# A change to a kernel

A Trainium2 kernel in raw Bass. Each change is traced through the code before it is run; then its result is given, and at the end why.

## The inputs

From the reference program:

~~~python
D_MODEL = 1024
BATCH = 1
SEQ = 256
DEPTH = 2
N_EVEN = (DEPTH + 1) // 2
N_ODD = DEPTH // 2
HEAD_DIM = 64
ATT_HEADS = D_MODEL // (2 * HEAD_DIM)
ATT_WIDTH = ATT_HEADS * HEAD_DIM
ROPE_DIM = HEAD_DIM // 4
ROPE_THETA = 500000.0
DILATED_BRANCHES = ((128, 1), (512, 4), (2048, 16))
ATT_BLOCK = 128
NEG_INF = -1e30
SSM_WIDTH = D_MODEL - ATT_WIDTH
SSM_GROUP = 16
SSM_GROUPS = SSM_WIDTH // SSM_GROUP
SSM_STATE = 64
EVEN_IN = 3 * ATT_WIDTH + SSM_WIDTH
LRU_WIDTH = D_MODEL
LRU_BLOCKS = 4
LRU_BLOCK_DIM = LRU_WIDTH // LRU_BLOCKS
CONV_WIDTH = 4
RG_C = 8.0
FFN_HIDDEN = -(-8 * D_MODEL // (3 * 256)) * 256
NORM_EPS = 1e-6
GRID_W = 64
ROPE_THETA_2 = 10000.0
Q_BLOCK = 128
EPS = 1e-6
N_MIXERS = 2
N_MEM = 256
MEM_HEADS = 4
MEM_HEAD_DIM = 128
MEM_W = MEM_HEADS * MEM_HEAD_DIM
MLA_HEADS = 8
MLA_Q_RANK = 384
MLA_KV_RANK = 256
MLA_NOPE = 128
MLA_ROPE = 64
MLA_V = 128
MLA_IN_W = MLA_Q_RANK + MLA_KV_RANK + MLA_ROPE
GQA_HEADS = 8
GQA_KV_HEADS = 2
GQA_HEAD_DIM = 128
def setup_inputs(seed=0):
    out = dict(first_inputs(seed))
    for name, value in second_inputs(seed + 1).items():
        if name != "x":
            out[name + "_2"] = value
    return out
def setup_inputs(seed=0):
    import zlib
    import numpy as np
    out = dict(_drawn_inputs(seed))
    spreads = {}
    factors = {'s5_a_re': 8.0,
     'rg_conv_b': 2.902,
     'rg_b_r': 8.0,
     'rg_b_i': 8.0,
     'mem_norm_2': 8.0,
     'norm_mix_2': 6.133,
     'memq_norm_2': 8.0,
     'memk_norm_2': 8.0,
     'mla_q_a_norm_2': 8.0,
     'mla_kv_a_norm_2': 8.0,
     'mla_q_norm_2': 8.0,
     'mla_k_norm_2': 8.0,
     'gqa_q_norm_2': 8.0,
     'gqa_k_norm_2': 8.0}
    for name, (base, spread) in spreads.items():
        noise = np.random.default_rng([zlib.crc32(name.encode()), seed]).standard_normal(out[name].shape)
        drawn = base * np.exp(spread * noise) if base else spread * noise
        out[name] = __import__('jax').numpy.asarray(drawn.astype(out[name].dtype))
    for name, factor in factors.items():
        out[name] = (out[name] * factor).astype(out[name].dtype)
    return out
~~~

## The kernel

This version passes the check below. Parts that the changes do not touch are left out, as marked.

~~~python
import numpy as np
import concourse.bass as bass
from concourse import mybir
from collections import namedtuple
from contextlib import ExitStack
F = 2816
CH = 2048
NR = 3
NW = 3
FAST = (2, 4, 6, 8)
NF = len(FAST)
SETS = (3, 6, 9)
NS = 2 * len(SETS)
BANKS = ((0, 1), (6, 7), (4, 5), (0, 2), (1, 3), (6, 7), (2, 4), (3, 5), (0, 1), (6, 4), (7, 5))
# ... lines 15 to 23 left out
def ffn_chunks(gate, up, uo, down, lead):
# ... lines 25 to 36 left out
    for ci in range(11):
        k = 2 * ci
        if ci in FAST:
# ... lines 40 to 94 left out
def pack(inputs, order):
    out = np.zeros((len(order), 128, CH), np.float32)
    for n, pieces in enumerate(order):
        at = 0
# ... lines 99 to 158 left out
    cs, sn = [], []
# ... lines 160 to 178 left out
def numbered(names):
    return {n: i + 1 for i, n in enumerate(names.split())}
# ... lines 181 to 192 left out
SIGNALS = """w0 w1 w2 hi lo used
    c_c c_id c_x0 c_x1 c_p c_i c_t c_B c_C c_m c_S c_bc c_tb c_gr c_mem c_o0 c_o1
    warm fills half fin turn hthi htlo x yg sq var rs hi2 rowsq hsq
    th an fold yhi ylo
# ... lines 197 to 199 left out
    sa sf sfh sr tr thi tlo tu ms eo cb gr gs gsh gsl qa qt qc cu c7 cv j1 j2 n1h n1l neg added0 added1
# ... lines 201 to 213 left out
def program(nc, A, PLAN, NCH):
# ... lines 215 to 223 left out
    with top:
        S = Signals(*[top.enter_context(nc.semaphore("s_" + n)) for n in SIGNALS.split()])
# ... lines 226 to 252 left out
        RAW = sb("RAW", [128, NR, CH])
# ... lines 254 to 369 left out
        def ydst(f, k):
            return (YAh, YAl, k) if k < 12 else (FB[f][0], FB[f][1], k - 12)
# ... lines 372 to 379 left out
        def fold_n(f, g):
            return 11 * f + g + 1
        FAST_AT = [2 * a + j for a in SETS for j in (0, 1)] + [22 + ci for ci in FAST]
        FASTS = {PLAN[FFNS[f]][i]: len(FAST_AT) * f + n for f in range(4) for n, i in enumerate(FAST_AT)}
# ... lines 384 to 394 left out
        def set_n(f, a):
            return len(SETS) * f + SETS.index(a)
# ... lines 397 to 401 left out
        def rests_ready(e, c):
            if c in ADDS:
                e.wait_ge((S.added0, S.added1)[ADDS.index(c)], 16)
# ... lines 405 to 420 left out
        def pe(e):
# ... lines 422 to 532 left out
            def rows_mm(cs, per, nkt, N, src, banks, before=None, hook=None, off=0, keep=None, at=None):
                k = 0
                for ci, c in enumerate(cs):
# ... lines 536 to 551 left out
            def fast_chunk(f, ci, c):
                i, m = FAST.index(ci), FASTS[c]
                hi, lo, j = ydst(f, 2 * ci)
# ... lines 555 to 561 left out
                def half_sum():
                    e.wait_ge(S.tlo, 4 * m + 2)
                    if i == 0:
                        e.wait_ge(S.ylo, fold_n(f, 10))
# ... lines 566 to 584 left out
            def set_mm(f, a, cs, folds):
                n, m0 = set_n(f, a), 4 * FASTS[cs[0]]
                C11, C21 = BANKS[a]
# ... lines 588 to 594 left out
                    return HTh[:, k, ts], HTl[:, k, ts]
                def sum_of(i, q):
                    w = slice(128 * q, 128 * q + 128)
                    return GSh[:, i, w], GSl[:, i, w]
                def add(b, x, w, start=False, stop=False):
                    return mm3(PS[:, b, :], *x, *w, start, stop, not (start or stop))
                def T(i, j, ready):
                    e.wait_ge(S.tlo, m0 + ready)
                    return set_t(f, a, i, j)
                def rows(c, k, t, half, b):
                    o = (k % 2) * 1024 + half * 512
                    return product(c, PS[:, b, :], (HTh, HTl), k, t, slice(o, o + 512), False, k == 7, True)
                def bank_free(b):
                    for g in in_bank(a, b):
                        e.wait_ge(S.ylo, fold_n(f, g))
                rests_ready(e, cs[0])
                bank_free(C11)
                add(C11, Y(0, 0, 0), W(0, 1), start=True)
                rests_ready(e, cs[1])
                add(C11, Y(1, 0, 0), W(1, 1), stop=True).then_inc(S.qa, 1)
                e.wait_ge(S.gsl, 2 * f + 2)
                bank_free(C12)
                add(C12, sum_of(0, 2), T(0, 0, 1), start=True).then_inc(S.qt, 1)
                add(C12, sum_of(1, 2), T(1, 0, 3), stop=True).then_inc(S.qt, 1)
                e.wait_ge(S.cu, n + 1)
                add(C22, sum_of(0, 1), T(0, 1, 2)).then_inc(S.qt, 1)
                add(C22, sum_of(1, 1), T(1, 1, 4)).then_inc(S.qt, 1)
                add(C11, Y(0, 1, 0), W(0, 2))
                add(C11, Y(1, 1, 0), W(1, 2))
                e.wait_ge(S.j1, n + 1)
                add(C22, sum_of(0, 0), T(0, 0, 5))
                add(C22, sum_of(1, 0), T(1, 0, 6)).then_inc(S.qc, 1)
                e.wait_ge(S.n1l, n + 1)
                for t, b in enumerate((C11, C21)):
                    for k in (4, 5):
                        rows(cs[2], k, t, 0, b)
                e.wait_ge(S.cv, n + 1)
                add(C12, sum_of(0, 3), W(0, 3)).then_inc(S.used, 1)
                add(C12, sum_of(1, 3), W(1, 3)).then_inc(S.used, 1)
                add(C21, Y(0, 1, 1), T(0, 1, 7))
                add(C21, Y(1, 1, 1), T(1, 1, 8))
                e.wait_ge(S.j2, n + 1)
                rests_ready(e, cs[2])
                for t, b in enumerate((C12, C22)):
                    for k in (4, 5):
                        tk = rows(cs[2], k, t, 1, b)
                tk.then_inc(S.used, 1)
                folds()
                rests_ready(e, cs[3])
                for t in range(2):
                    for k in (6, 7):
                        for half in range(2):
                            tk = rows(cs[3], k, t, half, BANKS[a + half][t])
                tk.then_inc(S.used, 1)
            def wide_mm(cs, ed, src_of, before, behind=None, at=0, f=None):
                n, fast = len(cs), f is not None
                def both(c, k, t):
                    hi, lo, j = src_of(k)
                    for half in range(2):
                        o = (k % 2) * 1024 + half * 512
                        tk = product(c, PS[:, 2 * t + half, :], (hi, lo), j, t, slice(o, o + 512), k == 0,
                                     k == 2 * n - 1 or fast and t == 1 and half == 1 and k == 2 * FAST[-1] - 1, fast and k > 2 * FAST[-1])
                    return tk
                for ci, c in enumerate(cs[:-2]):
                    if c in FASTS:
                        before(ci)
                        fast_chunk(f, ci, c)
                        continue
                    rests_ready(e, c)
                    before(ci)
                    for t in range(2):
                        for k in (2 * ci, 2 * ci + 1):
                            tk = both(c, k, t)
                    tk.then_inc(S.used, 1)
                    if ci == at and behind:
                        behind()
                for t in range(2 if ed < 8 else 1):
                    for i in range(4):
                        c = cs[n - 2 + i // 2]
                        if t == 0 and i % 2 == 0:
                            rests_ready(e, c)
                            before(n - 2 + i // 2)
                        if f is not None and i == 0:
                            e.wait_ge(S.cb, 8 * f + 4 * t + 4)
                        if t == 1 and i == 3 and ed < 8:
                            turn(ed, 0)
                        tk = both(c, 2 * n - 4 + i, t)
                        if t == 0 and i == 3:
                            tk.then_inc(S.half, 1)
                        if t == 1 and i % 2:
                            tk.then_inc(S.used, 1)
                if ed == 8:
                    e.wait_ge(S.cb, 8 * f + 8)
                    last_rows(cs, src_of)
# ... lines 689 to 700 left out
            def ffn(f, ed):
                cs = PLAN[FFNS[f]]
                AN = FB[f][4]
                def fold(g):
                    b = FOLD_BANK[g]
                    for h in in_bank(g, b):
                        e.wait_ge(S.ylo, fold_n(f, h))
                    for t in range(2):
                        e.wait_ge(S.an, gt_n(f, g, t))
                        for j in range(2):
                            o = j * 256 + t * 128
                            tk = transp(PS[:, b, o:o + 128], AN[:, g % 2, t, 128 * j:128 * j + 128])
                    tk.then_inc(S.fold, 1)
                def free(g, b):
                    for h in in_bank(g, b):
                        e.wait_ge(S.ylo, fold_n(f, h))
                    for h, t in [(h, BANKS[h].index(b)) for h in range(g) if b in BANKS[h]][-1:]:
                        e.wait_ge(S.an, gt_n(f, h, t))
                def group(g, folds=None):
                    for n, c in enumerate(cs[2 * g:2 * g + 2]):
                        if n and folds:
                            folds()
                        rests_ready(e, c)
                        for t, b in enumerate(BANKS[g]):
                            if n == 0:
                                free(g, b)
                            for k in range(4 * n, 4 * n + 4):
                                w = slice(512 * (k % 4), 512 * (k % 4) + 512)
                                tk = product(c, PS[:, b, :], (HTh, HTl), k, t, w, k == 0, k == 7)
                        tk.then_inc(S.used, 1)
                def two_folds(g):
                    fold(g)
                    fold(g + 1)
                edge_mm(cs[0:2], 4, 512, BANKS[0], ed)
                group(1)
                group(2, lambda: two_folds(0))
                set_mm(f, 3, cs[6:10], lambda: fold(2))
                group(5, lambda: two_folds(3))
                set_mm(f, 6, cs[12:16], lambda: fold(5))
# ... lines 740 to 746 stand in the diff
                    for q in range(4):
                        tk = transp(PS[:, 6 + ri, 128 * q:128 * q + 128], AB[:, ri, 4 * q:4 * q + 4, :].rearrange("p j c -> p (j c)"))
                tk.then_inc(S.bet, 1)
            def direct_terms():
                e.wait_ge(S.pd, PD["CF"])
                e.wait_ge(S.bbe, 2)
                for q in range(4):
                    for ri in range(2):
                        for j in range(4):
                            tk = e.matmul(PS[32 * j:32 * j + 32, 6, 32 * q:32 * q + 32], BS[:, ri, 4 * q + j, :], CFo[:, ri, 4 * q + j, :],
                                          start=q == 0 and ri == 0, stop=q == 3 and ri == 1)
                tk.then_inc(S.k0p, 1)
            def b_u(q):
                if q:
                    e.wait_ge(S.bread, q)
                for half in range(2):
                    if half:
                        e.wait_ge(S.bhalf, q + 1)
                    for par, B in enumerate((BBe, BB)):
                        for ri in range(2):
                            for j in (2 * half, 2 * half + 1):
                                rows, o = slice(32 * j, 32 * j + 32), 256 * half + 128 * ri
                                tk = e.matmul(PS[:, 4 + j % 2, o:o + 128], B[rows, ri, q, :], uT[rows, q, par:256:2],
                                              start=half == 0 and par == 0 and ri == 0, stop=half == 1 and par == 1 and ri == 1)
                    tk.then_inc(S.bu if half else S.bhalf, 1)
            def c_h(q):
# ... lines 773 to 777 left out
                for j in range(4):
                    rows = slice(32 * j, 32 * j + 32)
                    e.matmul(PS[rows, b, 0:128], K0[rows, q, :], uT[rows, q, 0:256:2], start=True, stop=False)
                if q == 0:
                    e.wait_ge(S.pp, PP["CF"])
                for n, i in enumerate((0, 3, 1, 2)):
# ... lines 784 to 856 left out
            def attention_ahead(base, heads, P, PT, Y, ready, fill, pvfree, tfree=None):
                def products(h):
# ... lines 859 to 862 left out
                    for t in range(2):
                        for i, (q, k) in enumerate(parts):
# ... lines 865 to 972 left out
            wide_mm(PLAN["ev_out"], 1, lambda k: (YAh, YAl, EV_OUT[k // 2] + k % 2), ev_ready, ev_behind)
# ... lines 974 to 994 left out
            def first(fn):
# ... lines 996 to 1018 left out
            rows_mm(PLAN["mem01"], 4, 8, 512, MT, (2, 3), first(lambda t: e.wait_ge(S.tg, 3 + t)))
            rows_mm(PLAN["od2"], 4, 8, 512, HT, (0, 1), first(lambda t: e.wait_ge(S.kz, 1 + t)),
                    at={1: [lambda: gain_turn(KZ, "memk0", (4, 5), lambda jp: e.wait_ge(S.tg, 5 + jp))]})
            rows_mm(PLAN["od3"], 4, 8, 512, HT, (6, 7), first(lambda t: e.wait_ge(S.tg, 7 + t)), at={1: [lambda: od_turn(2)]})
            wide_mm(PLAN["od_out"], 3, lambda k: (YAh, YAl, k), out_ready, lambda: od_turn(3))
            ffn(1, 3)
            def c_turn(ks, b):
                for i, k in enumerate(ks):
# ... lines 1027 to 1112 left out
            wide_mm(PLAN["out0"], 5, lambda k: (YAh, YAl, OUT0[k // 2] + k % 2), lambda ci: e.wait_ge(S.ol, 3 + ci), lambda: finish2(8))
# ... lines 1114 to 1143 left out
            wide_mm(PLAN["out1"], 7, lambda k: (YAh, YAl, k), lambda ci: e.wait_ge(S.ol, 9 + ci), lambda: finish3(8))
            ffn(3, 7)
        def act(e):
            n_split = [1]
            def split_hi(c, w=slice(0, CH)):
                e.activation(WH[:, c % NW, w], RAW[:, c % NR, w], ACT.Copy).then_inc(S.hi, 1)
            def feed(c, ed=0):
                while n_split[0] <= min(c + NW, NCH - 1):
                    n = n_split[0]
                    e.wait_ge((S.w0, S.w1, S.w2)[n % NR], 16 * ((n - 1) // NR + 1))
                    if n >= NW:
                        e.wait_ge(S.used, n - NW + 1)
                    if n in ADDS:
                        e.activation(WL[:, n % NW, :], RAW[:, n % NR, :], ACT.Copy, scale=-1.0).then_inc(S.neg, 1)
                    if ed:
                        e.activation(WH[:, n % NW, 0:1024], RAW[:, n % NR, 0:1024], ACT.Copy).then_inc(S.hi2, 1)
# ... lines 1160 to 1197 left out
            def rows_mm(cs, hook=None, last=True):
                for ci, c in enumerate(cs):
# ... lines 1200 to 1203 left out
            def sums_hi(c):
                m = FASTS[c]
                e.wait_ge(S.used, c - 1)
                for q, n in enumerate(T_ORDER):
                    e.wait_ge(S.tr, 4 * m + (2, 3, 3, 4)[q])
                    copy(TSh[:, n, :], TR_[:, n, :]).then_inc(S.thi, 1)
            def wide_mm(cs, ed, behind=None, after=(), at=0, f=None):
                post = 1 <= ed <= 4
                for ci, c in enumerate(cs[:-2]):
                    if ci == at and behind:
                        behind()
                    if f is not None and ci + 1 == FAST[-1]:
                        e.wait_ge(S.ms, 3 * f + 1)
                        copy(FB[f][5][:, 0, :], PS[:, 5, :]).then_inc(S.eo, 1)
                    feed(c)
                    if f is not None and ci + 2 in FAST:
                        sums_hi(cs[ci + 2])
                    if ci < len(after):
                        after[ci]()
                if post:
                    e.wait_ge(S.half, ed)
                    post_squares(ed, 0)
                feed(cs[-2], ed if ed < 8 else 0)
                def second(j):
                    if post and j == 0:
                        e.wait_ge(S.used, cs[-1] + 1)
                        post_squares(ed, 1)
                if ed < 8:
                    turn(ed, 0, second)
            def ffn(f, ed):
# ... lines 1234 to 1244 left out
                def kept(g):
                    e.wait_ge(S.fold, fold_n(f, g))
                    copy(SR[:, g % 2, 384:512], PS[:, FOLD_BANK[g], 128:256]).then_inc(S.sa, 1)
                def fold(g):
                    hi, lo, j = ydst(f, 2 * g)
                    if g in FAST:
                        n = FAST.index(g)
                        kept(g)
                        e.wait_ge(S.sr, 3 * (NF * f + n) + 3)
                        copy(hi[:, j:j + 2, :], pair(FOLD_BANK[g])).then_inc(S.yhi, 1)
                        copy(FB[f][6][:, n, :], SR[:, g % 2, 0:384]).then_inc(S.sfh, 1)
                        return
                    e.wait_ge(S.fold, fold_n(f, g))
                    copy(hi[:, j:j + 2, :], pair(FOLD_BANK[g])).then_inc(S.yhi, 1)
# ... lines 1259 to 1262 left out
                def group(g, *folds):
                    feed(cs[2 * g])
                    feed(cs[2 * g + 1])
                    for g_ in folds:
                        fold(g_)
                    tanh(g)
                def set_hi(a, i):
                    m0 = 4 * FASTS[cs[2 * a]]
                    e.wait_ge(S.used, cs[2 * a - 2 + i])
                    for j in range(2):
                        e.wait_ge(S.tr, m0 + 2 * i + j + 1)
                        copy(set_t(f, a, i, j)[0], TR_[:, 2 * i + j, :]).then_inc(S.thi, 1)
                def late_hi(a, i, j):
                    m0 = 4 * FASTS[cs[2 * a]]
                    e.wait_ge(S.tr, m0 + 5 + 2 * i + j)
                    e.wait_ge(S.qt, 4 * set_n(f, a) + 1 + i + 2 * j)
                    copy(set_t(f, a, i, j)[0], TR_[:, 2 * i + j, :]).then_inc(S.thi, 1)
                def half_of(c, i):
                    n = c + NW
                    if i == 0:
                        assert n_split[0] == n
                        e.wait_ge((S.w0, S.w1, S.w2)[n % NR], 16 * ((n - 1) // NR + 1))
                        e.wait_ge(S.used, c + 1)
                    copy(halves(WH, n, NW, i), halves(RAW, n, NR, i)).then_inc(S.hi if i else S.n1h, 1)
                    n_split[0] = n + i
                def column_set(a, *folds):
                    n = set_n(f, a)
                    C11, C12, C22 = BANKS[a][0], *BANKS[a + 1]
                    half_of(cs[2 * a - 1], 0)
                    e.wait_ge(S.qa, n + 1)
# ... lines 1293 to 1312 stand in the diff
                    feed(cs[2 * a + 3])
                def two_folds(g):
                    fold(g)
                    fold(g + 1)
                edge_mm(cs[0:2], ed)
                tanh(0)
                forms()
                feed(cs[1])
                feed(cs[2])
# ... lines 1322 to 1347 stand in the diff
                    if n:
                        e.wait_ge(S.hsq, n0 + nh * n)
                    for i in range(nh):
                        at = SO[name] + nh * n + i
                        squares(JK[:, d * i:d * i + d], z[:, d * i:d * i + d], d, st[:, at:at + 1]).then_inc(S.hsq, 1)
            def all_squares(out, src, d):
                e.activation(out, src, ACT.Square, scale=d ** -0.5).then_inc(S.hsq, 1)
            def evac(banks, dst, sem, n=512, scaled=True):
                for t in range(2):
                    copy(dst[:, t, 0:n], PS[:, banks[t], 0:n], st[:, 2 + t:3 + t] if scaled else 1.0).then_inc(sem, 1)
            def gain_turn(name, dst, gain, bks, tiles=4):
                for jp in range(tiles // 2):
                    e.wait_ge(S.gturn, GT[name] + jp + 1)
                    copy(dst(2 * jp), pair(bks[jp]), gain).then_inc(S.gout, 1)
            def mem_hi(i):
                for j in range(4):
                    e.wait_ge(S.mt, 4 * i + j + 1)
                    for k in (2 * j, 2 * j + 1):
                        hi, _, kk = mem_tile(i, k)
                        tk = copy(hi[:, kk, :], PS[:, MEM_BANKS[i][j], 256 * (k % 2):256 * (k % 2) + 256], col("mem_norm_2", k))
                    tk.then_inc(S.mhi, 1)
            def mem_squares(i):
                for t in range(2):
                    if t:
                        e.wait_ge(S.msq, 2 * i + 1)
                    squares(JK[:, :], MN[:, t, :], 1024, st[:, 16 + t:17 + t]).then_inc(S.msq, 1)
# ... lines 1374 to 1404 left out
            e.wait_ge(S.w1, 16)
# ... lines 1406 to 1531 left out
            wide_mm(PLAN["ev_out"], 1, lambda: attn_out(2, 7, 2), (gated,))
# ... lines 1533 to 1637 left out
            wide_mm(PLAN["od_out"], 3, last_heads)
            ffn(1, 3)
            def c_turn(n, ks, b):
                e.wait_ge(S.ct, n)
                for i, k in enumerate(ks):
# ... lines 1643 to 1743 left out
            wide_mm(PLAN["out0"], 5, lambda: attn_group(8, HEADS2, 2, 4))
# ... lines 1745 to 1774 left out
            wide_mm(PLAN["out1"], 7, lambda: attn_group(20, HEADS3, 2, 8))
# ... lines 1776 to 1781 left out
        def dve(e):
# ... lines 1783 to 1785 left out
            def split_lo(c, w=slice(0, CH)):
                e.tensor_tensor(WL[:, c % NW, w], RAW[:, c % NR, w], WH[:, c % NW, w].bitcast(f32), SUB).then_inc(S.lo, 1)
            def feed(c, ed=0):
                while n_split[0] <= min(c + NW, NCH - 1):
# ... lines 1790 to 1793 left out
                    if ed:
                        e.wait_ge(S.hi2, ed)
                        e.tensor_tensor(WL[:, n % NW, 0:1024], RAW[:, n % NR, 0:1024], WH[:, n % NW, 0:1024].bitcast(f32), SUB)
# ... lines 1797 to 1835 left out
            def rows_mm(cs, hook=None):
                for ci, c in enumerate(cs):
# ... lines 1838 to 1840 left out
            def sums(c):
                m = FASTS[c]
                B12, B11, B21, B22 = (RAW[:, c % NR, 512 * n:512 * n + 512] for n in range(4))
# ... lines 1844 to 1850 left out
            def sums_lo(c):
                m = FASTS[c]
                for q, n in enumerate(T_ORDER):
# ... lines 1854 to 1884 left out
            def wide_mm(cs, ed, behind=None, after=(), at=0, f=None):
                for ci, c in enumerate(cs[:-2]):
                    if ci == at and behind:
                        behind()
                    if f is not None and ci == 0:
                        sums(cs[FAST[0]])
                    if f is not None and ci + 1 == FAST[-1]:
                        combine_first(f)
                    if f is not None and ci == FAST[-1]:
                        combine_second(f, c)
                    feed(c)
                    if f is not None and ci and ci + 3 in FAST:
                        sums(cs[ci + 3])
                    if f is not None and ci + 2 in FAST:
                        sums_lo(cs[ci + 2])
                    if ci < len(after):
                        after[ci]()
                if ed <= 4:
                    e.wait_ge(S.c_bc, 16 * ed)
                    post_gain(ed, 0)
                    post_add(ed, 0)
                    feed(cs[-2], ed)
                    turn(ed, 0, lambda j: post_gain(ed, 1) if j == 0 else None)
                    post_add(ed, 1)
                    return
                e.wait_ge(S.half, ed)
                add(ed, 0)
                if ed < 8:
                    feed(cs[-2], ed)
                    turn(ed, 0)
                    e.wait_ge(S.used, cs[-1] + 1)
                    add(ed, 1)
                    return
                e.wait_ge(S.fin, 1)
                e.tensor_tensor(X[:, 1, 0:512], PS[:, 2, :], X[:, 1, 0:512], ADD).then_inc(S.x, 1)
                e.wait_ge(S.used, cs[-1] + 1)
                for q in range(2):
                    x = X[:, 1, 512 + 256 * q:768 + 256 * q]
                    e.tensor_tensor(x, PS[:, 3, 256 * q:256 * q + 256], x, ADD).then_inc(S.x, 1)
            def ffn(f, ed):
                cs = PLAN[FFNS[f]]
                TH, AN = FB[f][2], FB[f][4]
                def gate(g):
                    p = BANKS[g]
                    for t in range(2):
                        e.wait_ge(S.th, gt_n(f, g, t))
                        if g > 1 and t == 0:
                            e.wait_ge(S.fold, fold_n(f, g - 2))
                        e.scalar_tensor_tensor(AN[:, g % 2, t, :], PS[:, p[t], 256:512], st[:, 2 + t:3 + t], TH[:, g % 2, t, :],
                                               MUL, MUL).then_inc(S.an, 1)
# ... lines 1935 to 1940 stand in the diff
                    e.wait_ge(S.sf, 2 * n + 1)
                    e.tensor_tensor(R[:, 384:512], P[:, 384:512], R[:, 384:512], ADD).then_inc(S.sf, 1)
                    e.wait_ge(S.sf, 2 * n + 2)
                    e.tensor_tensor(R[:, 0:128], R[:, 384:512], P[:, 0:128], SUB).then_inc(S.sr, 1)
                    e.wait_ge(S.sr, 3 * n + 2)
                    e.tensor_tensor(R[:, 256:384], P[:, 256:384], R[:, 0:128], SUB).then_inc(S.sr, 1)
                def fold(g):
                    hi, lo, j = ydst(f, 2 * g)
                    if g in FAST:
                        n = NF * f + FAST.index(g)
                        form_sums(g)
                        e.wait_ge(S.yhi, fold_n(f, g))
                        rest(lo[:, j:j + 2, :], pair(FOLD_BANK[g]), hi[:, j:j + 2, :])
                        e.wait_ge(S.sfh, n + 1)
                        rest(FB[f][7][:, n % NF, :], SR[:, g % 2, 0:384], FB[f][6][:, n % NF, :]).then_inc(S.ylo, 1)
                        return
                    e.wait_ge(S.yhi, fold_n(f, g))
                    rest(lo[:, j:j + 2, :], pair(FOLD_BANK[g]), hi[:, j:j + 2, :]).then_inc(S.ylo, 1)
                def forms():
                    R = SR[:, 0, :].rearrange("p (a b) -> p a b", a=2)
                    out = JK[:, 512:1024], FB[f][5][:, 2, :]
                    for i, k in enumerate((0, 2)):
                        Q = out[i].rearrange("p (n c) -> p n c", c=128)
                        n, r = 8 * f + 4 * i, 2 * f + i
                        if i:
                            e.wait_ge(S.gs, n)
                        e.tensor_tensor(R, HTh[:, k:k + 2, :].bitcast(f32), HTl[:, k:k + 2, :].bitcast(f32), ADD).then_inc(S.gr, 1)
                        e.wait_ge(S.gr, r + 1)
                        e.tensor_tensor(Q[:, 0, :], R[:, 0, 128:256], R[:, 1, 128:256], ADD).then_inc(S.gs, 1)
                        e.tensor_tensor(Q[:, 2, :], R[:, 0, 0:128], R[:, 0, 128:256], SUB).then_inc(S.gs, 1)
                        e.wait_ge(S.gs, n + 1)
                        e.tensor_tensor(Q[:, 1, :], Q[:, 0, :], R[:, 0, 0:128], SUB).then_inc(S.gs, 1)
                        e.wait_ge(S.gs, n + 3)
                        e.tensor_tensor(Q[:, 3, :], R[:, 1, 0:128], Q[:, 1, :], SUB).then_inc(S.gs, 1)
                def forms_lo():
                    out = JK[:, 512:1024], FB[f][5][:, 2, :]
                    for i in range(2):
                        e.wait_ge(S.gsh, 2 * f + i + 1)
                        rest(FB[f][9][:, i, :], out[i], FB[f][8][:, i, :]).then_inc(S.gsl, 1)
                def group(g, *folds):
                    feed(cs[2 * g])
                    feed(cs[2 * g + 1])
                    for g_ in folds:
                        fold(g_)
                    gate(g)
                def set_raw(a, i):
                    c, m0 = cs[2 * a + i], 4 * FASTS[cs[2 * a]]
# ... lines 1988 to 1993 stand in the diff
                def set_rest(a, n, i, j):
                    e.wait_ge(S.thi, 4 * FASTS[cs[2 * a]] + n)
                    hi, lo = set_t(f, a, i, j)
                    rest(lo, TR_[:, 2 * i + j, :], hi).then_inc(S.tlo, 1)
                def late_raw(a, i, j):
                    c, m0 = cs[2 * a + i], 4 * FASTS[cs[2 * a]]
                    B12, B11, B21, B22 = (RAW[:, c % NR, 512 * n:512 * n + 512] for n in range(4))
                    e.wait_ge(S.tlo, m0 + 2 * i + j + 1)
                    if j == 0:
# ... lines 2003 to 2012 stand in the diff
                        e.wait_ge(S.hi, n + 4)
                    else:
                        assert n_split[0] == n
                        e.wait_ge(S.n1h, early[0] + 1)
                        early[0] += 1
                    rest(halves(WL, n, NW, i), halves(RAW, n, NR, i), halves(WH, n, NW, i)).then_inc(S.lo if i else S.n1l, 1)
                    n_split[0] = n + i
# ... lines 2020 to 2027 stand in the diff
                    e.wait_ge(S.c7, n + 1)
                    e.wait_ge(S.qt, 4 * n + 4)
                    e.tensor_tensor(PS[:, C21, :], PS[:, C22, :], M7, ADD).then_inc(S.j1, 1)
                    set_rest(a, 6, 1, 0)
                    late_raw(a, 1, 1)
                    half_rest(cs[2 * a - 1], 1)
                    gate(a - 1)
                    e.wait_ge(S.cv, n + 1)
# ... lines 2036 to 2045 stand in the diff
                    feed(cs[2 * a + 3])
                def two_folds(g):
                    fold(g)
                    fold(g + 1)
                turn(ed, 1)
                feed(cs[0] - 1)
                e.wait_ge(S.rowsq, 2 * ed + 2)
                e.wait_ge(S.htlo, htlo_n(ed, 1, 7))
                forms()
                feed(cs[0])
                e.wait_ge(S.rs, RSTD[f"row{ed}"])
                gate(0)
                feed(cs[1])
                forms_lo()
# ... lines 2060 to 2084 stand in the diff
                    for k in (2 * j, 2 * j + 1):
                        hi, lo, kk = mem_tile(i, k)
                        rest(lo[:, kk, :], PS[:, MEM_BANKS[i][j], 256 * (k % 2):256 * (k % 2) + 256], hi[:, kk, :],
                             col("mem_norm_2", k)).then_inc(S.mlo, 1)
            def scaled(name, zs, nh, d):
                e.wait_ge(S.rs, RSTD[name])
                for n, z in enumerate(zs):
                    zv = z.rearrange("p (h d) -> p h d", d=d)
                    r = st[:, SO[name] + nh * n:SO[name] + nh * n + nh]
                    e.tensor_tensor(zv, zv, r.unsqueeze(2).to_broadcast([128, nh, d]), MUL).then_inc(S.nz, 1)
            def head_sum(name, sq, d):
                n = 1024 // d
                e.wait_ge(S.hsq, HSQ[name] + 1)
                e.tensor_reduce(st[:, SO[name]:SO[name] + n], sq.rearrange("p a (h d) -> p (a h) d", d=d), AX.X, ADD).then_inc(S.hsum, 1)
            def reduce_2pi(x, n):
                k = pd.n
                e.tensor_scalar(n, x, 1.0 / TWO_PI, MAGIC, MUL, ADD).then_inc(S.pd, pd.up())
                e.wait_ge(S.pd, pd.n)
                e.tensor_scalar(n, n, MAGIC, None, SUB).then_inc(S.pd, pd.up())
                for cc in (C1, C2, C3):
                    e.wait_ge(S.pd, pd.n)
                    e.scalar_tensor_tensor(x, n, -cc, x, MUL, ADD).then_inc(S.pd, pd.up())
                e.wait_ge(S.pd, pd.n)
                e.tensor_scalar(x, x, 3.1415925, -3.1415925, ALU.min, ALU.max).then_inc(S.pd, pd.up())
            def first_split(i):
                e.wait_ge(S.hi, i + 1)
                split_lo(0, slice(512 * i, 512 * i + 512))
# ... lines 2112 to 2301 left out
            wide_mm(PLAN["ev_out"], 1, lambda: attn_lo(2, 7, 2), (gated,))
# ... lines 2303 to 2428 left out
            wide_mm(PLAN["od_out"], 3, last_heads)
            ffn(1, 3)
            def c_lo(n, ks, b):
                e.wait_ge(S.cth, n)
                for i, k in enumerate(ks):
# ... lines 2434 to 2558 left out
            wide_mm(PLAN["out0"], 5, last2)
# ... lines 2560 to 2597 left out
            wide_mm(PLAN["out1"], 7, last3)
            ffn(3, 7)
        def pool(e):
# ... lines 2601 to 2619 left out
            def gain_row(i, ed):
                e.wait_ge(S.x, x_n(ed, 1, 1))
                e.dma_start(BC[:, :], A["rows"][:, 1024 * i:1024 * i + 1024]).then_inc(S.c_bc, 16)
# ... lines 2623 to 2661 left out
            for n, Z in enumerate((Qn, Kn)):
                if n:
                    for i, c in enumerate(ADDS):
# ... lines 2665 to 2686 left out
            e.dma_start(BC[:, :], A["rows"][:, 0:1024]).then_inc(S.c_bc, 16)
# ... lines 2688 to 2707 left out
            e.dma_start(GR[:, :, :], A["rows"][:, 4096:4224].rearrange("p (a d) -> p a d", a=2)).then_inc(S.c_gr, 16)
# ... lines 2709 to 2724 left out
            e.dma_start(GRg[:, :, :], A["rows"][:, 4224:4480].rearrange("p (a d) -> p a d", a=2)).then_inc(S.c_gr, 16)
# ... lines 2726 to 2731 left out
        def sync(e):
            def weights(c):
                if c - NR in ADDS:
                    e.wait_ge(S.hi, c + 1)
                elif c >= NR:
                    e.wait_ge(S.lo, lo_n(c - NR))
                if c - NR in FASTS:
                    m = FASTS[c - NR]
                    e.wait_ge(S.tr, 4 * m + (4 if m % len(FAST_AT) >= NS or m % 2 else 6))
                e.dma_start(RAW[:, c % NR, :], A["w"][c]).then_inc((S.w0, S.w1, S.w2)[c % NR], 16)
# ... lines 2742 to 2781 left out
def kernel(**inputs):
# ... lines 2783 to 2787 left out
    rows = np.concatenate([a["norm_mix_post"][0], a["norm_mix_post"][1], a["norm_ffn_post"][0], a["norm_ffn_post"][1],
                           a["mla_q_norm_2"][0, 128:], a["mla_k_norm_2"][0, 128:], a["gqa_q_norm_2"][0], a["gqa_k_norm_2"][0]])
    arrays = {
        "w": pack(a, order),
        "cols": columns(a),
        "rows": np.ascontiguousarray(np.broadcast_to(rows[None, :], (128, rows.shape[0]))),
# ... lines 2794 to 2806 left out
~~~

## The check

Each version is built for the chip and then run in the instruction-level simulator with its race detector on. The run must end, and the outputs must be finite and agree with the reference within bounds. A version can fail by a data race, a semaphore race, a deadlock, NaN or inf, wrong values, a read of memory that it has not written, or a refusal by the build. The simulator fills memory that was never written with NaN and refuses most reads of bytes that still belong to an earlier tile. The race detector takes semaphore waits and drains, with what follows from them, as order. Queue order serves between TensorE's matmuls and transposes, except in the row-tile case below; on another engine it does not order a compute instruction's write after an earlier compute instruction's read, whatever the distance. It also counts as data races, when nothing orders them, two engines on one PSUM bank and 32-partition quadrant, reads included; two matmuls from different row tiles of one tiling mode into one bank and quadrant; and two Pool instructions in which different Q7 cores both read or both write the same 16 partitions, the cores being counted from each operand's start partition. A wait on an engine's compute instruction covers its earlier compute instructions. Most reads of SBUF or PSUM bytes last written under another tensor's name are refused, padding included.

## Change 1, to the kernel above

~~~diff
--- before.py
+++ after.py
@@ -740,7 +740,7 @@
                 group(8, lambda: two_folds(6))
                 set_mm(f, 9, cs[18:22], lambda: fold(8))
                 e.wait_ge(S.ylo, fold_n(f, 8))
-                wide_mm(cs[22:], ed + 1, lambda k: ydst(f, k), lambda ci: e.wait_ge(S.ylo, fold_n(f, 9 if ci == FAST[0] else ci)), lambda: two_folds(9), 1, f)
+                wide_mm(cs[22:], ed + 1, lambda k: ydst(f, k), lambda ci: e.wait_ge(S.ylo, fold_n(f, 9 if ci == FAST[0] else ci)), lambda: two_folds(9), 0, f)
             def b_turn():
                 e.wait_ge(S.pd, PD["AB_"])
                 for ri in range(2):
@@ -1293,20 +1293,24 @@
                     if a > SETS[0]:
                         e.wait_ge(S.an, gt_n(f, [g for g in range(a) if C22 in BANKS[g]][-1], 1))
                     copy(PS[:, C22, :], PS[:, C11, :]).then_inc(S.cu, 1)
-                    half_of(cs[2 * a - 1], 1)
                     e.wait_ge(S.qt, 4 * n + 2)
                     copy(FB[f][5][:, 3, :], PS[:, C12, :]).then_inc(S.c7, 1)
                     late_hi(a, 0, 0)
                     late_hi(a, 1, 0)
+                    half_of(cs[2 * a - 1], 1)
                     tanh(a - 1)
                     e.wait_ge(S.qc, n + 1)
                     copy(PS[:, C12, :], PS[:, C22, :]).then_inc(S.cv, 1)
                     late_hi(a, 0, 1)
                     late_hi(a, 1, 1)
+                    for g in folds[:-1]:
+                        if g not in FAST:
+                            fold(g)
                     feed(cs[2 * a])
                     feed(cs[2 * a + 1])
                     for g in folds:
-                        fold(g)
+                        if g in FAST or g == folds[-1]:
+                            fold(g)
                     feed(cs[2 * a + 2])
                     tanh(a)
                     tanh(a + 1)
@@ -1322,26 +1326,21 @@
                 tanh(1)
                 feed(cs[3])
                 fold(0)
-                fold(1)
                 set_hi(3, 0)
                 feed(cs[4])
                 set_hi(3, 1)
-                column_set(3, 2)
+                column_set(3, 1, 2)
                 set_hi(6, 0)
-                fold(3)
-                fold(4)
                 feed(cs[10])
                 set_hi(6, 1)
-                column_set(6, 5)
+                column_set(6, 3, 4, 5)
                 set_hi(9, 0)
-                fold(6)
-                fold(7)
                 feed(cs[16])
                 set_hi(9, 1)
-                column_set(9, 8)
+                column_set(9, 6, 7, 8)
                 if f < 3:
                     e.activation(st[:, 60:62], mh[:, 0:2], ACT.Exp)
-                wide_mm(cs[22:], ed + 1, lambda: two_folds(9), at=1, f=f)
+                wide_mm(cs[22:], ed + 1, lambda: two_folds(9), at=0, f=f)
             def head_squares(name, zs, nh, d):
                 n0 = HSQ[name]
                 for n, z in enumerate(zs):
@@ -1935,6 +1934,8 @@
                 def form_sums(g):
                     n, P, R = NF * f + FAST.index(g), PS[:, FOLD_BANK[g], :], SR[:, g % 2, :]
                     e.wait_ge(S.sa, n + 1)
+                    if FAST.index(g):
+                        e.wait_ge(S.ylo, fold_n(f, g - 2))
                     e.tensor_tensor(R[:, 128:256], P[:, 0:128], R[:, 384:512], SUB).then_inc(S.sr, 1)
                     e.tensor_tensor(P[:, 128:256], P[:, 384:512], R[:, 384:512], ADD).then_inc(S.sf, 1)
                     e.wait_ge(S.sr, 3 * n + 1)
@@ -1988,6 +1989,7 @@
                     B12, B11, B21, B22 = (RAW[:, c % NR, 512 * n:512 * n + 512] for n in range(4))
                     if m0 and i == 0:
                         e.wait_ge(S.tlo, m0)
+                    e.wait_ge((S.w0, S.w1, S.w2)[c % NR], 16 * ((c - 1) // NR + 1))
                     e.tensor_tensor(TR_[:, 2 * i, :], B22, B12, SUB).then_inc(S.tr, 1)
                     e.wait_ge(S.tr, m0 + 2 * i + 1)
                     e.tensor_tensor(TR_[:, 2 * i + 1, :], TR_[:, 2 * i, :], B11, ADD).then_inc(S.tr, 1)
@@ -2003,10 +2005,6 @@
                         e.tensor_tensor(TR_[:, 2 * i, :], B12, B11, SUB).then_inc(S.tr, 1)
                     else:
                         e.tensor_tensor(TR_[:, 2 * i + 1, :], B21, TR_[:, 2 * i + 1, :], SUB).then_inc(S.tr, 1)
-                def set_ahead(a, i):
-                    set_raw(a, i)
-                    set_rest(a, 2 * i + 1, i, 0)
-                    set_rest(a, 2 * i + 2, i, 1)
                 def half_rest(c, i):
                     n = c + NW
                     if i:
@@ -2020,8 +2018,6 @@
                 def column_set(a, *folds):
                     n = set_n(f, a)
                     C21, C22, M7 = BANKS[a][1], BANKS[a + 1][1], FB[f][5][:, 3, :]
-                    late_raw(a, 0, 0)
-                    late_raw(a, 0, 1)
                     late_raw(a, 1, 0)
                     half_rest(cs[2 * a - 1], 0)
                     set_rest(a, 5, 0, 0)
@@ -2036,10 +2032,14 @@
                     e.tensor_tensor(PS[:, C22, :], PS[:, C22, :], M7, ADD).then_inc(S.j2, 1)
                     set_rest(a, 7, 0, 1)
                     set_rest(a, 8, 1, 1)
+                    for g in folds[:-1]:
+                        if g not in FAST:
+                            fold(g)
                     feed(cs[2 * a])
                     feed(cs[2 * a + 1])
                     for g in folds:
-                        fold(g)
+                        if g in FAST or g == folds[-1]:
+                            fold(g)
                     feed(cs[2 * a + 2])
                     gate(a)
                     gate(a + 1)
@@ -2060,25 +2060,38 @@
                 feed(cs[2])
                 gate(1)
                 feed(cs[3])
-                set_ahead(3, 0)
+                set_raw(3, 0)
+                set_rest(3, 1, 0, 0)
+                set_rest(3, 2, 0, 1)
+                set_raw(3, 1)
                 fold(0)
-                fold(1)
                 feed(cs[4])
-                set_ahead(3, 1)
-                column_set(3, 2)
-                set_ahead(6, 0)
-                fold(3)
-                fold(4)
+                set_rest(3, 3, 1, 0)
+                set_rest(3, 4, 1, 1)
+                late_raw(3, 0, 0)
+                late_raw(3, 0, 1)
+                column_set(3, 1, 2)
+                set_raw(6, 0)
+                set_rest(6, 1, 0, 0)
+                set_rest(6, 2, 0, 1)
+                set_raw(6, 1)
                 feed(cs[10])
-                set_ahead(6, 1)
-                column_set(6, 5)
-                set_ahead(9, 0)
-                fold(6)
-                fold(7)
+                set_rest(6, 3, 1, 0)
+                set_rest(6, 4, 1, 1)
+                late_raw(6, 0, 0)
+                late_raw(6, 0, 1)
+                column_set(6, 3, 4, 5)
+                set_raw(9, 0)
+                set_rest(9, 1, 0, 0)
+                set_rest(9, 2, 0, 1)
+                set_raw(9, 1)
                 feed(cs[16])
-                set_ahead(9, 1)
-                column_set(9, 8)
-                wide_mm(cs[22:], ed + 1, lambda: two_folds(9), at=1, f=f)
+                set_rest(9, 3, 1, 0)
+                set_rest(9, 4, 1, 1)
+                late_raw(9, 0, 0)
+                late_raw(9, 0, 1)
+                column_set(9, 6, 7, 8)
+                wide_mm(cs[22:], ed + 1, lambda: two_folds(9), at=0, f=f)
             def mem_lo(i):
                 for j in range(4):
                     e.wait_ge(S.mhi, 4 * i + j + 1)
~~~

### Trace

1. The hunks, in order:
 - PE `ffn`: `wide_mm` argument `at` 1→0, so `two_folds(9)` follows the first wide chunk.
 - ACT `column_set`: `half_of(..., 1)` moves behind two `late_hi` copies. Among `folds[:-1]`, folds not in `FAST` run before the feeds, the others after (`yhi`, `sa`, `sfh`).
 - ACT `ffn`: standalone folds 1, 3, 4, 6, 7 move into `column_set(3, 1, 2)`, `(6, 3, 4, 5)`, `(9, 6, 7, 8)`; `at=0`.
 - DVE `form_sums`: a new `ylo` wait on group g-2.
 - DVE `set_raw`: a new wait on `w0/w1/w2`.
 - DVE: `set_ahead` is removed, and two `late_raw` calls leave `column_set`.
 - DVE `column_set`: the same fold split.
 - DVE `ffn`: the raw/rest order is written out, folds moved, `at=0`.

2. `at=0`. PE runs `two_folds(9)` behind chunk `cs[22]`. ACT and DVE call `behind()` before `feed(cs[22])`. PE's `before(0)` waits for `fold_n(f, 0)`, met long before. Chunk `cs[22]` was split by a feed three chunks earlier, since `feed(c)` runs to `c + NW`. DVE's `sums(cs[FAST[0]])` stands after `behind()`, as its printed order shows. No cycle appears here.

3. `half_of(..., 1)` after `late_hi(a,0,0)` and `late_hi(a,1,0)`. Those wait for `tr` at m0+5 and m0+7 and for `qt` at 4n+1 and 4n+2. DVE issues `late_raw(a,1,0)`, the m0+7 increment, before anything that needs the moved half. PE's two `qt` increments need `tlo` m0+1 and m0+3, already given by the early rests. DVE's `half_rest(..., 1)` comes after `late_raw(a,1,1)`, so it does not hold up the copies. PE wants `n1l` only after `qc`. The order is consistent.

4. The `tr` count with the raws moved together. For set 3: `set_raw(3,0)` gives m0+1, m0+2, and `set_raw(3,1)` gives m0+3, m0+4. Then `late_raw` gives 5 and 6 before `column_set`, and 7 and 8 within it. The readers use m0+2i+j+1 and m0+5+2i+j, which match. `late_raw(3,0,0)` waits for `tlo` m0+1, given by `set_rest(3,1,0,0)`; likewise for the others.

5. Is the chunk for the earlier `set_raw(a,1)` loaded? For set 3 it reads chunk `cs[7]` before `feed(cs[4])`. The added `e.wait_ge((S.w0, S.w1, S.w2)[c % NR], ...)` covers the load. Sync reloads that slot after the `lo` of `cs[4]`, which `feed(cs[1])` has produced. So the wait can be met.

6. Does DVE stall ahead of `fold(0)`? `set_rest(3,1,0,0)` needs `thi` from ACT's `set_hi(3,0)`, which follows ACT's `fold(0)`. That one needs only PE's fold 0, which stands inside `group(2)` and needs `an` from gate 0, already issued. DVE's `fold(0)` comes later and blocks nothing in that chain.

7. Now the order of folds. `FAST = (2, 4, 6, 8)`, `fold_n(f, g) = 11 * f + g + 1`, and every count assumes group order. The loops:
 - set 3, `folds = (1, 2)`: `folds[:-1] = (1,)`, 1 not in `FAST`, so 1 early; then 2. Order 1, 2.
 - set 6, `(3, 4, 5)`: 3 early; 4 skipped early; then 4, 5. Order 3, 4, 5.
 - set 9, `(6, 7, 8)`: 6 is in `FAST` and skipped early; 7 is not and runs early; then 6, then 8. Order 7, 6, 8.
 The last trip breaks group order on both engines.

8. What does that do to the counters at f = 0? Entering set 9's folds, ACT has incremented `yhi` for groups 0..5: value 6. ACT's early `fold(7)` waits for `S.fold >= 8`, available from PE's `two_folds(6)` in group 8. It copies and raises `yhi` to 7.
 DVE's early `fold(7)` runs `e.wait_ge(S.yhi, fold_n(f, g))`, which is 8. The value is 7, so DVE stops here.

9. Can the eighth `yhi` come without DVE? ACT goes on to the two feeds and then `fold(6)`. Its `kept(6)` raises `sa`, then it waits `e.wait_ge(S.sr, 3 * (NF * f + n) + 3)`. With n = `FAST.index(6)` = 2, that is 9. The `sr` increments come from DVE's `form_sums`, three per fast group. Groups 2 and 4 gave 6; the next three belong to `form_sums(6)`, which stands in DVE's later `fold(6)`, behind the blocked `fold(7)`. The `yhi` copy in ACT's `fold(6)` comes after that `sr` wait. If the feeds block ACT earlier, the result is the same.

10. Could another instruction raise either semaphore? In the printed FFN code `yhi` is raised only by ACT's `fold` and `sr` only by `form_sums`; `fold_n` gives 11 counts per FFN, leaving no spare. DVE waits on ACT and ACT waits on DVE.

11. Remaining places. `form_sums`' new wait for group 4 is `fold_n(f, 2)`, satisfied in order. For set 3 and set 6, late folds could also meet PE's `bank_free` waits; `in_bank` and `FOLD_BANK` are left out, so this is not decided. Such a wait would also only hang, not race. No new operand changes engine or memory.

12. Weighing: the cycle at set 9 of the first FFN depends on semaphore values alone and so holds on every schedule. Nothing printed shows an earlier race or bad read. The forecast is a hang: DVE at `yhi >= 8` in `fold(7)`, ACT at `sr >= 9` in `fold(6)` or behind a feed that DVE should have fed.

Verdict before the run: it deadlocks (chance of passing: 3 in 100).

### Result

The version deadlocked.

~~~text
DeadlockException: Deadlock detected!
simulate(): machine quiescent with 52 timeline(s) still parked — deadlock:
  core 0 I-1251: parked on SemWait { wait: SyncWait { sync_type: semaphore, id: 213, ant_name: Some("s_sr"), wait_mode: sem_ge_imm, wait_value: Some(9), wait_reg: None }, receive_overhead_ns: 8 }
  core 0 I-141: parked on SemWait { wait: SyncWait { sync_type: semaphore, id: 104, ant_name: Some("s_lo"), wait_mode: sem_ge_imm, wait_value: Some(36), wait_reg: None }, receive_overhead_ns: 0 }
  core 0 I-3599: parked on SemWait { wait: SyncWait { sync_type: semaphore, id: 141, ant_name: Some("s_yhi"), wait_mode: sem_ge_imm, wait_value: Some(8), wait_reg: None }, receive_overhead_ns: 7 }
  core 0 I-598: parked on SemWait { wait: SyncWait { sync_type: semaphore, id: 132, ant_name: Some("s_sq"), wait_mode: sem_ge_imm, wait_value: Some(3), wait_reg: None }, receive_overhead_ns: 35 }
[cut]
~~~

## Trying a fix

Steps 7 to 9 found this fault. I-3599, parked on `s_yhi` 8, is DVE's early `fold(7)`; I-1251, parked on `s_sr` 9, is ACT's late `fold(6)`. Only a fold not in `FAST` that leads its set may go early; both engines need that rule.

~~~diff
--- before.py
+++ after.py
@@ -1304,5 +1304,5 @@
                     late_hi(a, 0, 1)
                     late_hi(a, 1, 1)
-                    for g in folds[:-1]:
+                    for g in folds[:1]:
                         if g not in FAST:
                             fold(g)
@@ -1310,5 +1310,5 @@
                     feed(cs[2 * a + 1])
                     for g in folds:
-                        if g in FAST or g == folds[-1]:
+                        if g in FAST or g != folds[0]:
                             fold(g)
                     feed(cs[2 * a + 2])
@@ -2033,5 +2033,5 @@
                     set_rest(a, 7, 0, 1)
                     set_rest(a, 8, 1, 1)
-                    for g in folds[:-1]:
+                    for g in folds[:1]:
                         if g not in FAST:
                             fold(g)
@@ -2039,5 +2039,5 @@
                     feed(cs[2 * a + 1])
                     for g in folds:
-                        if g in FAST or g == folds[-1]:
+                        if g in FAST or g != folds[0]:
                             fold(g)
                     feed(cs[2 * a + 2])
~~~

Groups 1 and 3 stay early, and set 9 folds 6, 7, 8 behind its feeds, so `yhi`, `sr` and `ylo` again count in group order. Each group is still folded once. The risk is a second fault behind the first: the left-out `FOLD_BANK` may make a PE bank wait need a fold that now comes late, or the moved raws and `at=0` may bring a race. The run reached set 9, which speaks for sets 3 and 6. Chance of passing: 77 in 100.

The patched version passed the check.

The patched loops fold the groups in order in all three sets, and the run shows that no second fault that the check can see stood behind the first; the patched version was not run on a chip. The patch cures the fault and adds no wait. It gives up the early `fold(7)`, so set 9 folds nothing before its feeds. "Only a fold not in `FAST`" holds under the change's own rule: 6 and 7 both early would also keep the order.

## Why change 1 failed

The deciding rule comes from the code: a wait for a count stands for a given group only if the increments come in the order that `fold_n` assumes. Before the change, `fold(6)` and `fold(7)` stood as plain calls ahead of `column_set(9, 8)` on ACT and DVE, so group order was written into the program. A chip would hang too (not run): the Trainium skill's page on debugging hangs names unsatisfiable semaphore waits as a cause.

The trace in hindsight. The forecast was right. Step 7 decided it by running the last trip of the fold split, and steps 8 and 9 gave the two thresholds that the message shows. The message settles step 9's side remark: ACT passed the feeds and `kept(6)` before it parked. Step 11 left the `bank_free` waits open because `in_bank` and `FOLD_BANK` are left out. The patched version keeps folds 2 and 4, 5 after the feeds in sets 3 and 6, puts 6, 7, 8 there in set 9, and ends, so those late folds do not hang.

To carry over. When a change splits a list of steps by a property and runs part of it early, write out the resulting order for every list, the last included, and check it against each semaphore count that assumes the old order, such as `fold_n`.
